# A change to a kernel

A Trainium2 kernel in raw Bass. Each change is traced through the code before it is run; then its result is given, and at the end why.

## The inputs

From the reference program:

~~~python
D_MODEL = 1024
BATCH = 1
SEQ = 2048
DEPTH = 2
DEC_BATCH = 8
DEC_SEQ = 16
PAST_LEN = 256
CHUNK = 64
N_A_LAYERS = DEPTH // 2
N_B_LAYERS = DEPTH - N_A_LAYERS
CONV_WIDTH = 3
D_CONV = D_MODEL
N_HEADS = 16
HEAD_DIM = 64
D_ATTN = N_HEADS * HEAD_DIM
Q_BLOCK = 128
EPS = 1e-6
kernel_name = "yoco_shortconv_stickbreaking_step"
_drawn_inputs = setup_inputs
def setup_inputs(seed: int = 0) -> dict:
    key = jax.random.key(seed)
    ks = jax.random.split(key, 20)
    f32 = jnp.float32
    nrm = lambda k, shape, s: jax.random.normal(k, shape, f32) * s
    return {
        "x_prompt": nrm(ks[0], (BATCH, SEQ, D_MODEL), 1.0),
        "x_sample": nrm(ks[1], (DEC_BATCH, DEC_SEQ, D_MODEL), 1.0),
        "state_conv": nrm(ks[2], (N_A_LAYERS, DEC_BATCH, CONV_WIDTH - 1, D_CONV), 1.0),
        "cache_k": nrm(ks[3], (DEC_BATCH, PAST_LEN, N_HEADS, HEAD_DIM), 1.0),
        "cache_v": nrm(ks[4], (DEC_BATCH, PAST_LEN, N_HEADS, HEAD_DIM), 1.0),
        "a_norm_pre": 1.0 + nrm(ks[5], (N_A_LAYERS, D_MODEL), 0.02),
        "a_w_in": nrm(ks[6], (N_A_LAYERS, D_MODEL, 4 * D_CONV), D_MODEL ** -0.5),
        "a_conv_w": nrm(ks[7], (N_A_LAYERS, CONV_WIDTH, D_CONV), CONV_WIDTH ** -0.5),
        "a_w_out": nrm(ks[8], (N_A_LAYERS, D_CONV, D_MODEL), D_CONV ** -0.5),
        "a_norm_post": 1.0 + nrm(ks[9], (N_A_LAYERS, D_MODEL), 0.02),
        "kv_norm": 1.0 + nrm(ks[10], (D_MODEL,), 0.02),
        "w_k": nrm(ks[11], (D_MODEL, D_ATTN), D_MODEL ** -0.5),
        "w_v": nrm(ks[12], (D_MODEL, D_ATTN), D_MODEL ** -0.5),
        "b_norm_pre": 1.0 + nrm(ks[13], (N_B_LAYERS, D_MODEL), 0.02),
        "b_w_in": nrm(ks[14], (N_B_LAYERS, D_MODEL, 2 * D_ATTN), D_MODEL ** -0.5),
        "b_w_out": nrm(ks[15], (N_B_LAYERS, D_ATTN, D_MODEL), D_ATTN ** -0.5),
        "b_norm_post": 1.0 + nrm(ks[16], (N_B_LAYERS, D_MODEL), 0.02),
    }
def setup_inputs(seed=0):
    import zlib
    import numpy as np
    out = dict(_drawn_inputs(seed))
    spreads = {}
    factors = {'a_norm_post': 3.278, 'kv_norm': 2.886, 'b_norm_pre': 4.149, 'b_norm_post': 4.945}
    for name, (base, spread) in spreads.items():
        noise = np.random.default_rng([zlib.crc32(name.encode()), seed]).standard_normal(out[name].shape)
        drawn = base * np.exp(spread * noise) if base else spread * noise
        out[name] = __import__('jax').numpy.asarray(drawn.astype(out[name].dtype))
    for name, factor in factors.items():
        out[name] = (out[name] * factor).astype(out[name].dtype)
    return out
~~~

## The kernel

This version passes the check below. Parts that the changes do not touch are left out, as marked.

~~~python
import concourse.bass as bass
from concourse import mybir
from contextlib import ExitStack
import numpy as np
F32 = mybir.dt.float32
F32R = mybir.dt.float32r
ALU = mybir.AluOpType
ACT = mybir.ActivationFunctionType
P = 128
D = 1024
KT = D // P
SEQ = 2048
NB, NQ = 8, 16
# ... lines 14 to 16 left out
H, HD = 16, 64
SCALE = HD ** -0.5
EPS = 1e-6
CW = 3
GROUPS = [(0, 512), (512, 512), (1024, 384), (1408, 384), (1792, 384)]
NG = len(GROUPS)
PAIRS = 7
QT = SEQ // P
QG = 4
NGQ = QT // QG
MASKED = -1e30
def nothing(*_):
    pass
def token_tiles(eng, first, second, third=nothing):
# ... lines 31 to 48 left out
def apart(eng, passed):
    eng.sem_inc(passed, 1)
def make_tools(nc, ctx):
    def sb(name, shape, dt=F32):
        return ctx.enter_context(nc.sbuf_tensor(name, shape, dt))
# ... lines 54 to 56 left out
    def sem(name):
        sems.append(nc.alloc_semaphore(name))
# ... lines 59 to 66 left out
def phase_norm_in(nc, x_prompt, x_sample, ident, xh, xl):
    with ExitStack() as ctx:
        sb, pb, sem, sem2 = make_tools(nc, ctx)
# ... lines 70 to 83 left out
        def _(sp):
            def load(j, s):
                sp.wait_ge(xs_ready[s], j)
                if is_sample(j, s):
                    src = x_sample
                else:
                    src = x_prompt[bass.ds((2 * j + s) * P, P), :]
                sp.dma_start(x_in[:, s, :], src).then_inc(x_loaded[s], 16)
            token_tiles(sp, load, nothing)
        @block.scalar
        def _(act):
# ... lines 95 to 109 left out
        def _(dve):
            dve.memset(epsb[:, :], EPS).then_inc(eps_set, 1)
            def scale(j, s):
# ... lines 113 to 118 left out
            def low(j, s):
                at = bass.ds((2 * j + s) * P, P)
                dve.wait_ge(hi_done[s], j + 1)
                dve.tensor_tensor(xl[:, :, at], ps[:, s, :, :], xh[:, :, at].bitcast(F32),
                                  ALU.subtract).then_inc(lo_done[s], 1)
            token_tiles(dve, scale, low)
        @block.tensor
        def _(pe):
            def turn(j, s):
                pe.wait_ge(xs_ready[s], j + 1)
                pe.wait_ge(lo_done[s], j)
                for kt in range(KT):
                    mm = pe.transpose(ps[:, s, kt, :], xs[:, s, kt * P:(kt + 1) * P], ident[:, :])
                mm.then_inc(turned[s], 1)
            token_tiles(pe, turn, nothing)
def weight_stream(pool, n_iter, order, gains, raw, wh, wl, raw_loaded, scaled, hi_ready, w_ready, mm_done, passed):
    pool.wait_ge(*gains)
    with pool.Fori(0, n_iter) as c:
        for m, (view, gain) in enumerate(order):
# ... lines 138 to 140 left out
            apart(pool, passed)
# ... lines 142 to 150 left out
def project(pe, out, w_h, w_l, x_h, x_l, a, n):
    for kt in range(KT):
        r = slice(a, a + n)
        pe.matmul(out, w_h[:, kt, :], x_h[:, kt, r], start=(kt == 0), stop=False)
        pe.matmul(out, w_h[:, kt, :], x_l[:, kt, r], start=False, stop=False)
        mm = pe.matmul(out, w_l[:, kt, :], x_h[:, kt, r], start=False, stop=(kt == KT - 1))
    return mm
def phase_conv(nc, w_in, a_gain, conv_w, state_conv, ident, xh, xl, y_t, conv_p, conv_s):
    with ExitStack() as ctx:
        sb, pb, sem, sem2 = make_tools(nc, ctx)
# ... lines 161 to 167 left out
        u = sb("c_u", [P, 2 + SEQ])
# ... lines 169 to 188 left out
        blocks = [1, 2, 3, 0]
        w_v = w_in.rearrange("(kt p) (m c f) -> p kt m c f", p=P, m=4, f=P)
        tail = SEQ - GROUPS[-1][0]
        @block.sync
        def _(sp):
# ... lines 194 to 199 left out
            with sp.Fori(0, KT) as c:
                sp.wait_ge(evac[B], NG * (c + 2))
                sp.dma_start(y_t[bass.ds(c * P, P), :], sz[:, :]).then_inc(y_stored, 16)
# ... lines 203 to 208 left out
        def _(pool):
            weight_stream(pool, KT, [(lambda c, b=b: w_v[:, :, b, c, :], gain[:, :]) for b in blocks],
                          (consts, 16 * (2 + CW)), raw, wh, wl, raw_loaded, scaled, hi_ready, w_ready, mm_done, passed)
        @block.tensor
        def _(pe):
            pe.wait_ge(consts, 16 * (2 + CW))
            for c in range(KT):
                mm = pe.transpose(pm[:, 0, c * 16:(c + 1) * 16], st_rows[:, c * P:(c + 1) * P],
                                  ident[0:NB * 2, 0:NB * 2])
            mm.then_inc(st_turned, 1)
            with pe.Fori(0, KT) as c:
                for m in range(4):
                    s = m % 2
                    pe.wait_ge(w_ready[s], 2 * c + m // 2 + 1)
                    for g, (a, n) in enumerate(GROUPS):
                        pe.wait_ge(evac[(m - 1) % 4], NG * c + g + 1)
                        mm = project(pe, pg[g][:, 0:n], wh[s], wl[s], xh, xl, a, n)
                        mm.then_inc(mm_done[m], 1)
            pe.wait_ge(edge_done, 2 * KT)
            for c in range(KT):
                mm = pe.transpose(pm[0:18, c // 4, (c % 4) * P:(c % 4 + 1) * P], edge[:, c, :], ident[:, :])
            mm.then_inc(e_turned, 1)
        @block.scalar
        def _(act):
# ... lines 233 to 235 left out
            with act.Fori(0, KT) as c:
                for g, (a, n) in enumerate(GROUPS):
# ... lines 238 to 241 left out
                for g, (a, n) in enumerate(GROUPS):
# ... lines 243 to 249 left out
        def _(dve):
# ... lines 251 to 253 left out
            t_s = t[:, SEQ:T].rearrange("p (b q) -> p b q", q=NQ)
            with dve.Fori(0, KT) as c:
# ... lines 256 to 259 left out
                for g, (a, n) in enumerate(GROUPS):
                    dve.wait_ge(mm_done[HH], NG * c + g + 1)
                    dve.wait_ge(evac[C], NG * c + g + 1)
                    np_ = n if g < NG - 1 else tail
                    op = dve.tensor_tensor(u[:, 2 + a:2 + a + np_], pg[g][:, 0:np_], cg[:, a:a + np_], ALU.mult)
                    if g == NG - 1:
                        op = dve.tensor_tensor(
                            us[:, :, 2:2 + NQ], pg[g][:, np_:n].rearrange("p (b q) -> p b q", q=NQ),
                            cg[:, SEQ:T].rearrange("p (b q) -> p b q", q=NQ), ALU.mult)
# ... lines 269 to 273 left out
                dve.tensor_copy(edge[:, c, 0:2], u[:, SEQ:SEQ + 2]).then_inc(edge_done, 1)
                dve.tensor_copy(edge[:, c, 2:18].rearrange("p (b w) -> p b w", w=2),
                                us[:, :, NQ:NQ + 2]).then_inc(edge_done, 1)
                dve.tensor_scalar(t[:, 0:SEQ], u[:, 0:SEQ], cw[:, 0:1], None, ALU.mult).then_inc(taps, 1)
                dve.tensor_scalar(t_s, us[:, :, 0:NQ], cw[:, 0:1], None, ALU.mult).then_inc(taps, 1)
                dve.wait_ge(taps, 5 * c + 2)
                dve.scalar_tensor_tensor(t[:, 0:SEQ], u[:, 1:1 + SEQ], cw[:, 1:2], t[:, 0:SEQ],
# ... lines 281 to 284 left out
                dve.scalar_tensor_tensor(t[:, 0:SEQ], u[:, 2:2 + SEQ], cw[:, 2:3], t[:, 0:SEQ],
# ... lines 286 to 289 left out
                for g, (a, n) in enumerate(GROUPS):
# ... lines 291 to 293 left out
                for g, (a, n) in enumerate(GROUPS):
# ... lines 295 to 298 left out
def phase_out(nc, tag, parts, w_out, post_gain, x_prompt, x_sample, ident, out_prompt, out_sample, x32):
    with ExitStack() as ctx:
        sb, pb, sem, sem2 = make_tools(nc, ctx)
# ... lines 302 to 318 left out
        pt = pb(tag + "pt", [P, 2, KT, P])
# ... lines 320 to 330 left out
        norms = 2 if x32 is not None else 1
        @block.sync
        def _(sp):
# ... lines 334 to 338 left out
            def load(j, s):
                at = bass.ds((2 * j + s) * P, P)
                sp.wait_ge(y_lo[s], j)
                for i, v in enumerate(views):
                    sp.dma_start(y_in[:, s, i, :, :], v[:, :, at]).then_inc(y_loaded[s], 16)
                sp.wait_ge(summed[s], j)
                src = x_sample if is_sample(j, s) else x_prompt[bass.ds((2 * j + s) * P, P), :]
                sp.dma_start(x_in[:, s, :], src).then_inc(x_loaded[s], 16)
            token_tiles(sp, load, nothing)
        @block.gpsimd
        def _(pool):
            def store(j, s):
                pool.wait_ge(summed[s], j + 1)
                apart(pool, passed)
                dst = out_sample if is_sample(j, s) else out_prompt[bass.ds((2 * j + s) * P, P), :]
                pool.dma_start(dst, xn[:, s, :]).then_inc(stored[s], 16)
            token_tiles(pool, nothing, store)
# ... lines 356 to 358 left out
        def _(act):
# ... lines 360 to 369 left out
            def rms(src, j, s, k):
# ... lines 371 to 373 left out
                act.activation(std[:, s, k:k + 1], ss[:, s, k:k + 1], ACT.Sqrt, scale=1.0 / D,
                               bias=epsb[:, :]).then_inc(std_ready[s], 1)
            def tail(j, s):
                act.wait_ge(mm_done[s], j + 1)
                rms(ph[:, s, :], j, s, 0)
                if x32 is not None:
                    act.wait_ge(summed[s], j + 1)
                    rms(xn[:, s, :], j, s, 1)
            def keep(j, s):
                if x32 is not None:
                    act.wait_ge(turned[s], j + 1)
                    act.activation(x32[:, :, bass.ds((2 * j + s) * P, P)], pt[:, s, :, :],
                                   ACT.Copy).then_inc(kept[s], 1)
            act.wait_ge(consts, 17)
            token_tiles(act, split, tail, keep)
        @block.vector
        def _(dve):
# ... lines 391 to 409 left out
            def tail(j, s):
                inverse(j, s, 0)
                dve.wait_ge(stored[s], 16 * j)
                dve.scalar_tensor_tensor(xn[:, s, :], ph[:, s, :], rstd[:, s, 0:1], gain[:, :],
                                         ALU.mult, ALU.mult).then_inc(normed[s], 1)
                dve.wait_ge(normed[s], j + 1)
                dve.wait_ge(x_loaded[s], 16 * (j + 1))
                dve.tensor_tensor(xn[:, s, :], xn[:, s, :], x_in[:, s, :], ALU.add).then_inc(summed[s], 1)
                if x32 is not None:
                    inverse(j, s, 1)
                    dve.wait_ge(turned[1 - s], j + s)
                    dve.tensor_scalar(xs[:, :], xn[:, s, :], rstd[:, s, 1:2], None, ALU.mult).then_inc(scaled, 1)
            dve.wait_ge(consts, 17)
            token_tiles(dve, split, tail)
        @block.tensor
        def _(pe):
            pe.wait_ge(w_lo, KT)
            def multiply(j, s):
                pe.wait_ge(y_lo[s], j + 1)
                pe.wait_ge(normed[s], j)
                for n in range(2):
                    r = slice(n * 512, (n + 1) * 512)
                    for kt in range(KT):
# ... lines 433 to 435 left out
                        mm = pe.matmul(o, yl[s][:, kt, :], wh[:, kt, r], start=False, stop=(kt == KT - 1))
                mm.then_inc(mm_done[s], 1)
            def turn(j, s):
                if x32 is not None:
                    pe.wait_ge(scaled, 2 * j + s + 1)
                    pe.wait_ge(kept[s], j)
                    for kt in range(KT):
                        mm = pe.transpose(pt[:, s, kt, :], xs[:, kt * P:(kt + 1) * P], ident[:, :])
                    mm.then_inc(turned[s], 1)
            token_tiles(pe, multiply, turn)
def phase_qkvz(nc, w_k, w_v, w_qz, kv_gain, b_gain, ident, x32, xl, qh_t, ql_t, kh_t, kl_t, sz_t,
               k_prompt, v_prompt, k_sample, v_sample):
    with ExitStack() as ctx:
        sb, pb, sem, sem2 = make_tools(nc, ctx)
# ... lines 450 to 459 left out
        rows = sb("q_rows", [P, 2, 4, P])
        pg = [pb(f"q_pg{g}", [P, 512]) for g in range(NG)]
        pt = pb("q_pt", [P, 2, 4, P])
        raw_loaded, scaled, hi_ready, w_ready = (
            sem2("q_raw_loaded"), sem2("q_scaled"), sem2("q_hi_ready"), sem2("q_w_ready"))
        passed, passed_sp = sem("q_passed"), sem("q_passed_sp")
# ... lines 466 to 471 left out
        K, V, Q, Z = range(4)
# ... lines 473 to 475 left out
        def uses(kinds, m, g):
            n = [(mm, gg) for mm in kinds for gg in range(NG)]
            s = (NG * m + g) % 2
            same = [x for x in n if (NG * x[0] + x[1]) % 2 == s]
            return s, len(same), same.index((m, g))
        @block.sync
        def _(sp):
# ... lines 483 to 485 left out
            def rows_out(c, m, g):
# ... lines 487 to 489 left out
                apart(sp, passed_sp)
                out_p, out_s = ((k_prompt, k_sample), (v_prompt, v_sample))[m]
                nt, np_ = n // P, (min(a + n, SEQ) - a) // P
                cols = bass.ds(c * P, P)
                sp.dma_start(out_p[a:a + np_ * P, cols].rearrange("(i p) f -> p i f", p=P),
                             rows[:, s, 0:np_, :]).then_inc(rows_stored[s], 16)
                if np_ < nt:
                    sp.dma_start(out_s[:, cols], rows[:, s, np_, :]).then_inc(rows_stored[s], 16)
                else:
                    sp.sem_inc(rows_stored[s], 16)
            with sp.Fori(0, KT) as c:
                at = bass.ds(c * P, P)
                for m in (K, V, Q, Z):
                    for g, (a, n) in enumerate(GROUPS):
                        if m in (K, Q):
                            s, per, k = uses((K, Q), m, g)
                            for part, done, dst in ((hi, high, (kh_t, qh_t)), (lo, low, (kl_t, ql_t))):
                                sp.wait_ge(done[s], per * c + k + 1)
                                sp.dma_start(dst[m == Q][at, a:a + n], part[:, s, 0:n].bitcast(F32))\
                                  .then_inc(hl_stored[s], 16)
                        if m == Z:
                            s, per, k = uses((Z,), m, g)
                            sp.wait_ge(gated, NG * (c + 1) + g + 1)
                            sp.dma_start(sz_t[at, a:a + n], gate[:, s, 0:n]).then_inc(gate_stored[s], 16)
# ... lines 514 to 522 left out
        def _(pool):
# ... lines 524 to 527 left out
        def _(pe):
            pe.wait_ge(x_lo, NG)
            def turn(c, m, g):
# ... lines 531 to 533 left out
                for i in range(GROUPS[g][1] // P):
                    mm = pe.transpose(pt[:, s, i, :], full[:, s, i * P:(i + 1) * P], ident[:, :])
                mm.then_inc(turned[s], 1)
            def bank_read(c, m, g):
                if m == K:
                    pe.wait_ge(gated, NG * c + g + 1)
                else:
                    kinds, done = ((K, Q), low) if m - 1 in (K, Q) else ((K, V), whole)
                    s, per, k = uses(kinds, m - 1, g)
                    pe.wait_ge(done[s], per * c + k + 1)
            with pe.Fori(0, KT) as c:
                for m in range(4):
                    s = m % 2
                    pe.wait_ge(w_ready[s], 2 * c + m // 2 + 1)
                    for g, (a, n) in enumerate(GROUPS):
                        bank_read(c, m, g)
                        mm = project(pe, pg[g][:, 0:n], wh[s], wl[s], xh, xl, a, n)
                        mm.then_inc(mm_done[m], 1)
                        if m in (K, V) and g >= 1:
                            turn(c, m, g - 1)
                        if m in (V, Q) and g == 0:
                            turn(c, m - 1, NG - 1)
        def rows_copy(act, c, m, g):
# ... lines 557 to 560 left out
            act.activation(rows[:, s, 0:nt, :], pt[:, s, 0:nt, :], ACT.Copy).then_inc(rowed[s], 1)
        @block.scalar
        def _(act):
            for g, (a, n) in enumerate(GROUPS):
                act.activation(xh[:, :, a:a + n], x32[:, :, a:a + n], ACT.Copy).then_inc(x_hi, 1)
            with act.Fori(0, KT) as c:
                for m in range(4):
                    for g, (a, n) in enumerate(GROUPS):
# ... lines 569 to 586 left out
        def _(dve):
            for g, (a, n) in enumerate(GROUPS):
                dve.wait_ge(x_hi, g + 1)
                dve.tensor_tensor(xl[:, :, a:a + n], x32[:, :, a:a + n], xh[:, :, a:a + n].bitcast(F32),
                                  ALU.subtract).then_inc(x_lo, 1)
            dve.sem_inc(gated, NG)
            with dve.Fori(0, KT) as c:
                for m in (K, Q):
                    for g, (a, n) in enumerate(GROUPS):
                        s, per, k = uses((K, Q), m, g)
                        if m == K:
                            ws, wper, wk = uses((K, V), m, g)
                            dve.wait_ge(whole[ws], wper * c + wk + 1)
                            dve.wait_ge(hl_stored[s], 32 * (per * c + k))
                            dve.tensor_copy(hi[:, s, 0:n], pg[g][:, 0:n]).then_inc(high[s], 1)
                        dve.wait_ge(high[s], per * c + k + 1)
                        dve.wait_ge(hl_stored[s], 32 * (per * c + k))
                        dve.tensor_tensor(lo[:, s, 0:n], pg[g][:, 0:n], hi[:, s, 0:n].bitcast(F32),
                                          ALU.subtract).then_inc(low[s], 1)
Z_W = 1024
ORDER = list(reversed(range(NGQ)))
PIECES = [(i, p, min(p + Z_W, (i + 1) * P)) for g in ORDER for i in range(QG * g, QG * (g + 1))
          for p in reversed(range(0, (i + 1) * P, Z_W))]
BLOCKS = [(g, kb) for g in ORDER for kb in range(QG * (g + 1))]
N_PIECE, N_BLOCK = len(PIECES), len(BLOCKS)
POOL_TILES = (0, 1)
def piece_uses(n):
    return sum(PIECES[m][0] % 2 == PIECES[n][0] % 2 for m in range(n))
# ... lines 615 to 629 stand in the diff
        q2 = [sb(f"a_q{s}", [P, SEQ], F32R) for s in range(2)]
        kh2 = [sb(f"a_kh{s}", [P, SEQ], F32R) for s in range(2)]
# ... lines 632 to 638 stand in the diff
        atl = [sb(f"a_atl{s}", [P, QG * P], F32R) for s in range(4)]
        o_sb = sb("a_o", [P, 2, QG * P])
        pz = pb("a_pz", [P, 2, Z_W])
        pt = pb("a_pt", [P, 2, QG * P])
        po = pb("a_po", [P, 2, QG * P])
        passed, passed_sp = sem("a_passed"), sem("a_passed_sp")
        qk_loaded, v_loaded = sem2("a_qk_loaded"), sem2("a_v_loaded")
        v_hi, v_ready = sem2("a_v_hi"), sem2("a_v_ready")
        z_ready, z_used = sem2("a_z_ready"), sem2("a_z_used")
        scanned, weighted, one_set = sem2("a_scanned"), sem2("a_weighted"), sem("a_one_set")
        t_ready, at_hi, at_ready, av_done = (sem2("a_t_ready"), sem2("a_at_hi", 4), sem2("a_at_ready", 4),
                                             sem2("a_av_done", 4))
        o_read, o_stored = sem2("a_o_read"), sem2("a_o_stored")
        block = ctx.enter_context(nc.Block())
# ... lines 653 to 686 stand in the diff
                rows = bass.ds((2 * pr + hh) * HD, HD)
                for dst, top, bottom in ((q2, qh_t, ql_t), (kh2, kh_t, kh_t), (kl2, kl_t, kl_t)):
                    sp.dma_start(dst[hh][0:HD, :].bitcast(F32), top[rows, 0:SEQ]).then_inc(qk_loaded[hh], 16)
                    sp.dma_start(dst[hh][HD:P, :].bitcast(F32), bottom[rows, 0:SEQ]).then_inc(qk_loaded[hh], 16)
            def load_v(pr, hh):
# ... lines 692 to 714 stand in the diff
        def _(pe):
            def score(pr, hh, n):
                i, p0, p1 = PIECES[n]
                if n == 0:
                    pe.wait_ge(qk_loaded[hh], 96 * (pr + 1))
                s = n % 2
                pe.wait_ge(z_used[s], (2 * pr + hh) * per_z + n // 2)
                for r0 in range(p0, p1, 512):
                    r1 = min(r0 + 512, p1)
                    o = pz[:, s, r0 - p0:r1 - p0]
                    lhs = q2[hh][:, i * P:(i + 1) * P]
                    pe.matmul(o, lhs, kh2[hh][:, r0:r1], start=True, stop=False)
                    if r1 == (i + 1) * P:
                        pe.matmul(pz[:, s, r1 - P - p0:r1 - p0], identr[:, :], maskr[:, :],
                                  start=False, stop=False)
                    mm = pe.matmul(o, lhs, kl2[hh][:, r0:r1], start=False, stop=True)
                mm.then_inc(z_ready[s], 1)
            def multiply(pr, hh, b):
                g, kb = BLOCKS[b]
                c0, s = max(0, kb - QG * g) * P, b % 4
                if kb == 0:
                    pe.wait_ge(o_read[g % 2], group_uses(pr, hh, g))
                pe.wait_ge(at_ready[s], (2 * pr + hh) * per_at + b // 4 + 1)
                o = po[:, g % 2, c0:QG * P]
                last = kb == QG * (g + 1) - 1
                pe.matmul(o, v2[hh][:, kb, :, :], ath[s][:, c0:], start=(kb == 0), stop=False,
                          skip_group_check=True)
                pe.matmul(o, v2[hh][:, kb, :, :], atl[s][:, c0:], start=False, stop=last,
                          skip_group_check=True).then_inc(av_done[s], 1)
            def value(pr, hh, b):
                g, kb = BLOCKS[b]
                if b == 0:
                    pe.wait_ge(v_ready[hh], pr + 1)
                if kb == 0:
                    for i in (QG * g + 2, QG * g + 3):
                        pe.wait_ge(weighted[i % 2], (2 * pr + hh) * per_i + tile_uses(i))
# ... lines 751 to 757 stand in the diff
                    multiply(pr, hh, b - 2)
                elif hh == 1:
                    multiply(pr, 0, N_BLOCK + b - 2)
            def tail(pr, hh, g):
# ... lines 762 to 781 stand in the diff
                g, kb = BLOCKS[b]
                c0, s = max(0, kb - QG * g) * P, b % 4
                act.wait_ge(t_ready[b % 2], (2 * pr + hh) * (N_BLOCK // 2) + b // 2 + 1)
                act.wait_ge(av_done[s], (2 * pr + hh) * per_at + b // 4)
                act.activation(ath[s][:, c0:], pt[:, b % 2, c0:], ACT.Copy).then_inc(at_hi[s], 1)
            def tail(pr, hh, g):
# ... lines 788 to 798 stand in the diff
        def _(dve):
            def score(pr, hh, n):
                i, p0, p1 = PIECES[n]
                s, at = i % 2, SEQ - (i + 1) * P
                dve.wait_ge(z_used[n % 2], (2 * pr + hh) * per_z + n // 2 + 1)
                if p1 == (i + 1) * P:
                    dve.wait_ge(weighted[s], (2 * pr + hh) * per_i + piece_uses(n))
                    start = 1.0
                else:
                    dve.wait_ge(scanned[s], (2 * pr + hh) * per_i + piece_uses(n))
                    start = prod[:, s, at + p1:at + p1 + 1]
                back = keep[:, s, p0:p1][:, ::-1]
                dve.tensor_tensor_scan(prod[:, s, at + p0:at + p1][:, ::-1], back, back, start,
                                       ALU.mult, ALU.bypass).then_inc(scanned[s], 1)
                if i % QG not in POOL_TILES:
                    weight(dve, pr, hh, n)
            def value(pr, hh, b):
                g, kb = BLOCKS[b]
                c0, s = max(0, kb - QG * g) * P, b % 4
# ... lines 818 to 828 stand in the diff
                if PIECES[n][0] % QG in POOL_TILES:
                    weight(pool, pr, hh, n)
            def split_v(pr, hh):
                pool.wait_ge(v_loaded[hh], 16 * (pr + 1))
                apart(pool, passed)
                pool.tensor_copy(v2[hh][:, :, 0, :], v_in[:, hh, :, :]).then_inc(v_hi[hh], 1)
# ... lines 835 to 853 stand in the diff
        sb, pb, sem, sem2 = make_tools(nc, ctx)
        NK, HH, KB = PAST + NQ, H // 2, PAST // P
        q_all = sb("s_q", [P, H, P])
        knh = sb("s_knh", [P, H, P], F32R)
        knl = sb("s_knl", [P, H, P], F32R)
        q_pad = [sb(f"s_q_pad{s}", [P, HH * (P + NQ)], F32R) for s in range(2)]
        k_in = sb("s_k_in", [P, KB, H, 2, HD])
        v_in = sb("s_v_in", [P, KB, D])
        vn_in = sb("s_vn_in", [NQ, D])
        kth = sb("s_kth", [P, H, PAST], F32R)
        ktl = sb("s_ktl", [P, H, PAST], F32R)
        v2 = sb("s_v2", [P, KB, H, 2, HD], F32R)
        vn2 = sb("s_vn2", [NQ, H, 2, HD], F32R)
        a = sb("s_a", [P, 2, NK])
        keep = sb("s_keep", [P, 2, NK])
        prod = sb("s_prod", [P, 2, NK + 1])
        ath = [sb(f"s_ath{s}", [P, KB + 1, P], F32R) for s in range(2)]
        atl = [sb(f"s_atl{s}", [P, KB + 1, P], F32R) for s in range(2)]
        o_sb = sb("s_o", [P, H, P])
        pz = pb("s_pz", [P, 2, 512])
        pt = pb("s_pt", [P, 2, 4, P])
        po = pb("s_po", [P, H, P])
        loaded, k_loaded, v_loaded = sem("s_loaded"), sem("s_k_loaded"), sem("s_v_loaded")
        zeroed, q_set = sem("s_zeroed"), sem2("s_q_set")
        k_turned, k_hi, k_lo = sem2("s_k_turned"), sem2("s_k_hi"), sem2("s_k_lo")
        v_hi, v_lo = sem("s_v_hi"), sem("s_v_lo")
        z_ready, z_used, scanned, weighted = sem2("s_z_ready"), sem2("s_z_used"), sem2("s_scanned"), sem2("s_weighted")
        a_turned, at_hi, at_lo, av_done = sem2("s_a_turned"), sem2("s_at_hi"), sem2("s_at_lo"), sem2("s_av_done")
        o_read, o_stored = sem("s_o_read"), sem("s_o_stored")
        block = ctx.enter_context(nc.Block())
        NROUND = KB * H // 4
        new = slice(SEQ, T)
        head_major = lambda ap: ap[:, new].rearrange("(h d) t -> d h t", d=HD)
        @block.sync
        def _(sp):
            for dst, top, bottom in ((q_all, qh_t, ql_t), (knh, kh_t, kh_t), (knl, kl_t, kl_t)):
                for part, src in ((slice(0, HD), top), (slice(HD, P), bottom)):
                    d = dst[part, :, :] if dst is q_all else dst[part, :, :].bitcast(F32)
                    sp.dma_start(d, head_major(src)).then_inc(loaded, 16)
            with sp.Fori(0, NB) as b:
                sp.wait_ge(k_turned[1], NROUND // 2 * b)
                for twin in range(2):
                    for kb in range(KB):
                        sp.dma_start(k_in[:, kb, :, twin, :],
                                     cache_k[b, kb * P:(kb + 1) * P, :].rearrange("p (h d) -> p h d", d=HD))\
                          .then_inc(k_loaded, 16)
                sp.wait_ge(v_lo, 2 * b)
                sp.dma_start(v_in[:, :, :], cache_v[b, :, :].rearrange("(kb p) n -> p kb n", p=P))\
                  .then_inc(v_loaded, 16)
                sp.dma_start(vn_in[:, :], v_sample[bass.ds(b * NQ, NQ), :]).then_inc(v_loaded, 16)
            sp.wait_ge(o_read, 4)
            for part, dst in ((slice(0, HD), oa_t), (slice(HD, P), ob_t)):
                sp.dma_start(head_major(dst), o_sb[part, :, :]).then_inc(o_stored, 16)
            sp.wait_ge(o_stored, 32)
        @block.tensor
        def _(pe):
            pe.wait_ge(loaded, 96)
            with pe.Fori(0, NB) as b:
                pe.wait_ge(k_loaded, 32 * KB * (b + 1))
                for r in range(NROUND):
                    s, kb = r % 2, r // (H // 4)
# ... lines 915 to 917 left out
                    for i in range(4):
                        h = (4 * r + i) % H
                        mm = pe.transpose(pt[:, s, i, :], k_in[:, kb, h, :, :], ident[:, :])
                    mm.then_inc(k_turned[s], 1)
                for f in range(2):
# ... lines 923 to 927 left out
                    for j in range(HH):
                        o = pz[:, f, 0:PAST]
                        pe.matmul(o, lhs[j], kth[:, HH * f + j, :], start=(j == 0), stop=False)
                        pe.matmul(o, lhs[j], ktl[:, HH * f + j, :], start=False, stop=(j == HH - 1))
                    for j in range(HH):
                        o = pz[:, f, PAST:NK]
                        at = bass.ds(b * NQ, NQ)
                        pe.matmul(o, lhs[j], knh[:, HH * f + j, at], start=(j == 0), stop=False)
                        pe.matmul(o, lhs[j], knl[:, HH * f + j, at], start=False, stop=False)
                    pe.matmul(o, identr[:, :], mask_r[:, :], start=False, stop=True).then_inc(z_ready[f], 1)
                for f in range(2):
                    pe.wait_ge(weighted[f], b + 1)
                    for kb in range(KB):
                        pe.transpose(pt[:, f, kb, :], a[:, f, kb * P:(kb + 1) * P], ident[:, :])
                    pe.transpose(pt[0:NQ, f, KB, :], a[:, f, PAST:NK], ident[:, :]).then_inc(a_turned[f], 1)
                pe.wait_ge(v_lo, 2 * (b + 1))
                for f in range(2):
                    pe.wait_ge(at_lo[f], 2 * (b + 1))
                    for j in range(HH):
                        h = HH * f + j
                        o = po[:, h, bass.ds(b * NQ, NQ)]
                        c = slice(j * NQ, (j + 1) * NQ)
                        for kb in range(KB):
                            pe.matmul(o, v2[:, kb, h, :, :], ath[f][:, kb, c], start=(kb == 0), stop=False)
                            pe.matmul(o, v2[:, kb, h, :, :], atl[f][:, kb, c], start=False, stop=False)
                        pe.matmul(o, vn2[:, h, :, :], ath[f][0:NQ, KB, c], start=False, stop=False)
                        mm = pe.matmul(o, vn2[:, h, :, :], atl[f][0:NQ, KB, c], start=False, stop=True)
                    mm.then_inc(av_done[f], 1)
        @block.scalar
        def _(act):
            with act.Fori(0, NB) as b:
                for r in range(NROUND):
                    s, kb, h0 = r % 2, r // (H // 4), (4 * r) % H
                    act.wait_ge(k_turned[s], NROUND // 2 * b + r // 2 + 1)
                    if r == 0:
                        act.wait_ge(z_ready[1], b)
                    act.activation(kth[:, h0:h0 + 4, kb * P:(kb + 1) * P], pt[:, s, :, :],
                                   ACT.Copy).then_inc(k_hi[s], 1)
                act.wait_ge(v_loaded, 32 * (b + 1))
                act.wait_ge(av_done[1], b)
                split = lambda ap: ap.rearrange("p kb (h d) -> p (kb h) d", d=HD)
                act.activation(v2[:, :, :, 0, :].rearrange("p kb h d -> p (kb h) d"), split(v_in[:, :, :]),
                               ACT.Copy).then_inc(v_hi, 1)
                act.activation(vn2[:, :, 0, :], vn_in[:, :].rearrange("p (h d) -> p h d", d=HD),
                               ACT.Copy).then_inc(v_hi, 1)
                for f in range(2):
                    act.wait_ge(z_ready[f], b + 1)
                    act.wait_ge(a_turned[f], b)
                    act.activation(a[:, f, :], pz[:, f, 0:NK], ACT.Sigmoid, scale=SCALE)
                    act.wait_ge(scanned[f], b)
                    act.activation(keep[:, f, :], pz[:, f, 0:NK], ACT.Sigmoid, scale=-SCALE)\
                       .then_inc(z_used[f], 1)
                for f in range(2):
                    act.wait_ge(a_turned[f], b + 1)
                    act.wait_ge(av_done[f], b)
                    act.activation(ath[f][:, 0:KB, :], pt[:, f, 0:KB, :], ACT.Copy).then_inc(at_hi[f], 1)
                    act.activation(ath[f][0:NQ, KB, :], pt[0:NQ, f, KB, :], ACT.Copy).then_inc(at_hi[f], 1)
            act.wait_ge(av_done[1], NB)
            for n in range(4):
                act.activation(o_sb[:, 4 * n:4 * n + 4, :], po[:, 4 * n:4 * n + 4, :], ACT.Copy)\
                   .then_inc(o_read, 1)
        @block.vector
        def _(dve):
            for f in range(2):
                dve.memset(q_pad[f][:, :].bitcast(F32), 0.0).then_inc(zeroed, 1)
                dve.memset(prod[:, f, NK:NK + 1], 1.0).then_inc(zeroed, 1)
            dve.wait_ge(zeroed, 4)
            dve.wait_ge(loaded, 96)
            with dve.Fori(0, NB) as b:
                for f in range(2):
                    dve.wait_ge(z_ready[f], b)
                    dve.tensor_copy(q_pad[f][:, :].rearrange("p (j r) -> p j r", r=P + NQ)[:, :, 0:NQ],
                                    q_all[:, HH * f:HH * (f + 1), bass.ds(b * NQ, NQ)]).then_inc(q_set[f], 1)
                for r in range(NROUND):
                    s, kb, h0 = r % 2, r // (H // 4), (4 * r) % H
                    at = slice(kb * P, (kb + 1) * P)
                    dve.wait_ge(k_hi[s], NROUND // 2 * b + r // 2 + 1)
                    dve.tensor_tensor(ktl[:, h0:h0 + 4, at], pt[:, s, :, :],
                                      kth[:, h0:h0 + 4, at].bitcast(F32), ALU.subtract).then_inc(k_lo[s], 1)
                dve.wait_ge(v_hi, 2 * (b + 1))
                split = lambda ap: ap.rearrange("p kb (h d) -> p (kb h) d", d=HD)
                part = lambda i: v2[:, :, :, i, :].rearrange("p kb h d -> p (kb h) d")
                dve.tensor_tensor(part(1), split(v_in[:, :, :]), part(0).bitcast(F32), ALU.subtract)\
                   .then_inc(v_lo, 1)
                dve.tensor_tensor(vn2[:, :, 1, :], vn_in[:, :].rearrange("p (h d) -> p h d", d=HD),
                                  vn2[:, :, 0, :].bitcast(F32), ALU.subtract).then_inc(v_lo, 1)
                for f in range(2):
                    dve.wait_ge(z_used[f], b + 1)
                    dve.wait_ge(weighted[f], b)
                    dve.tensor_tensor_scan(prod[:, f, 0:NK][:, ::-1], keep[:, f, :][:, ::-1],
# ... lines 1018 to 1020 left out
                    dve.tensor_tensor(a[:, f, :], a[:, f, :], prod[:, f, 1:NK + 1], ALU.mult)\
                       .then_inc(weighted[f], 1)
                for f in range(2):
                    dve.wait_ge(at_hi[f], 2 * (b + 1))
                    dve.tensor_tensor(atl[f][:, 0:KB, :], pt[:, f, 0:KB, :], ath[f][:, 0:KB, :].bitcast(F32),
                                      ALU.subtract).then_inc(at_lo[f], 1)
                    dve.tensor_tensor(atl[f][0:NQ, KB, :], pt[0:NQ, f, KB, :],
                                      ath[f][0:NQ, KB, :].bitcast(F32), ALU.subtract).then_inc(at_lo[f], 1)
def build(nc, x_prompt, x_sample, state_conv, cache_k, cache_v, a_norm_pre, a_w_in, a_conv_w, a_w_out,
# ... lines 1030 to 1032 left out
    heads = lambda ap: ap.rearrange("b t h d -> (b t) (h d)")
    xp, xsm, yp, ysm = flat(x_prompt), flat(x_sample), flat(y_prompt), flat(y_sample)
    kp, vp, ks, vs = heads(k_prompt), heads(v_prompt), heads(k_sample), heads(v_sample)
    def scratch(name, shape):
        return nc.dram_tensor(name, shape, F32, kind="Internal").ap()
    y_t, qh_t, ql_t, kh_t, kl_t, sz_t, oa_t, ob_t = (
        scratch(n, [D, T]) for n in ("y_t", "qh_t", "ql_t", "kh_t", "kl_t", "sz_t", "oa_t", "ob_t"))
    x1 = scratch("x1", [T, D])
    with ExitStack() as ctx:
        sb, pb, sem, sem2 = make_tools(nc, ctx)
# ... lines 1043 to 1049 left out
        with nc.Block() as block:
            @block.sync
            def _(sp):
# ... lines 1053 to 1055 left out
            def _(dve):
# ... lines 1057 to 1060 left out
        with ExitStack() as act_ctx:
# ... lines 1062 to 1064 left out
            with nc.sbuf_tensor("a_xh", [P, KT, T], F32R) as xh:
# ... lines 1066 to 1070 left out
            phase_out(nc, "f_", [y_t], a_w_out[0], a_norm_post[0], xp, xsm, ident,
                      x1[0:SEQ, :], x1[SEQ:T, :], x32)
            phase_qkvz(nc, w_k, w_v, b_w_in[0], kv_norm, b_norm_pre[0], ident, x32, at_slab("b_xl", F32R),
                       qh_t, ql_t, kh_t, kl_t, sz_t, kp, vp, ks, vs)
        phase_attend(nc, qh_t, ql_t, kh_t, kl_t, vp, ident, identr, maskr, oa_t, ob_t)
        phase_attend_sample(nc, qh_t, ql_t, kh_t, kl_t, cache_k.rearrange("b t h d -> b t (h d)"),
                            cache_v.rearrange("b t h d -> b t (h d)"), vs, ident, identr, mask_sr, oa_t, ob_t)
        phase_out(nc, "g_", [oa_t, ob_t, sz_t], b_w_out[0], b_norm_post[0], x1[0:SEQ, :], x1[SEQ:T, :], ident,
# ... lines 1079 to 1081 left out
_OUTS = [(1, SEQ, D), (NB, NQ, D), (1, 1, 2, D), (1, NB, 2, D), (1, SEQ, H, HD), (1, SEQ, H, HD),
         (NB, NQ, H, HD), (NB, NQ, H, HD)]
def kernel(**inputs):
# ... lines 1085 to 1092 left out
    args = [nc.dram_tensor("in_" + n, a.shape, F32, kind="ExternalInput").ap() for n, a in arrays.items()]
    args += [nc.dram_tensor(f"out_{i}", s, F32, kind="ExternalOutput").ap() for i, s in enumerate(_OUTS)]
    build(nc, *args)
    r = run_bass_kernel_spmd(nc, [{"in_" + n: a for n, a in arrays.items()}], core_ids=[0])
    return tuple(r.results[0][f"out_{i}"] for i in range(len(_OUTS)))
~~~

## The check

Each version is built for the chip and then run in the instruction-level simulator with its race detector on. The run must end, and the outputs must be finite and agree with the reference within bounds. A version can fail by a data race, a semaphore race, a deadlock, NaN or inf, wrong values, a read of memory that it has not written, or a refusal by the build. The simulator fills memory that was never written with NaN and refuses most reads of bytes that still belong to an earlier tile.

## Change 1, to the kernel above

~~~diff
--- before.py
+++ after.py
@@ -615,15 +615,17 @@
 def tile_uses(i):
     last = max(n for n, x in enumerate(PIECES) if x[0] == i)
     return piece_uses(last) + 1
-def merged(g, with_scores):
-    blocks = [b for b, x in enumerate(BLOCKS) if x[0] == g]
-    pieces = [n for n, x in enumerate(PIECES) if x[0] // QG == (g - 1) % NGQ] if with_scores else []
-    out, done = [], 0
-    for k, n in enumerate(pieces):
-        upto = 2 + k * (len(blocks) - 4) // (len(pieces) - 1)
-        out += [("value", b) for b in blocks[done:upto]] + [("score", n)]
-        done = max(done, upto)
-    return out + [("value", b) for b in blocks[done:]]
+LEAD = 10000
+PE_LEAD, DVE_LEAD = LEAD + 1000, LEAD - 1500
+def cycle(lead):
+    total = sum(p1 - p0 for _, p0, p1 in PIECES)
+    items = [(b * total / N_BLOCK, "value", b, 0) for b in range(N_BLOCK)]
+    at = 0
+    for n, (_, p0, p1) in enumerate(PIECES):
+        early = at < lead
+        items.append((at - lead + total * early, "score", n, int(early)))
+        at += p1 - p0
+    return [x[1:] for x in sorted(items)]
 def phase_attend(nc, qh_t, ql_t, kh_t, kl_t, v_prompt, ident, identr, maskr, oa_t, ob_t):
     with ExitStack() as ctx:
         sb, pb, sem, sem2 = make_tools(nc, ctx)
@@ -632,7 +634,7 @@
         kl2 = [sb(f"a_kl{s}", [P, SEQ], F32R) for s in range(2)]
         v_in = sb("a_v_in", [P, 2, QT, HD])
         v2 = [sb(f"a_v{s}", [P, QT, 2, HD], F32R) for s in range(2)]
-        a = sb("a_a", [P, 2, QG, SEQ])
+        a = [sb(f"a_a{g}", [P, QG, QG * P * (g + 1)]) for g in range(NGQ)]
         keep = sb("a_keep", [P, 2, SEQ])
         prod = sb("a_prod", [P, 2, SEQ + 1])
         ath = [sb(f"a_ath{s}", [P, QG * P], F32R) for s in range(4)]
@@ -653,34 +655,32 @@
         NPAIR = H // 2
         group_end = [BLOCKS.index((g, QG * (g + 1) - 1)) // 4 + 1 for g in range(NGQ)]
         per_z, per_i, per_at = N_PIECE // 2, N_PIECE // 2, N_BLOCK // 4
+        ENDS = {BLOCKS.index((g, QG * (g + 1) - 1)): g for g in range(1, NGQ)}
         def group_uses(pr, hh, g):
             return (2 * pr + hh) * (NGQ // 2) + ORDER.index(g) // 2
-        def heads(step, last):
-            for hh in range(2):
-                for g in ORDER:
-                    nxt = (0, hh, g - 1) if g else (0, 1, NGQ - 1) if hh == 0 else (1, 0, NGQ - 1)
-                    step(hh, g, None if last and nxt[0] else nxt)
-        def all_heads(eng, prologue, step):
-            prologue()
+        def all_heads(eng, lead, score, value=nothing, tail=nothing):
+            def pair(pr, last):
+                for hh in range(2):
+                    for what, n, ahead in cycle(lead):
+                        if what == "value":
+                            value(pr, hh, n)
+                            if n - 3 in ENDS:
+                                tail(pr, hh, ENDS[n - 3])
+                            if n == 2 and hh == 1:
+                                tail(pr, 0, 0)
+                        elif not ahead:
+                            score(pr, hh, n)
+                        elif hh == 0:
+                            score(pr, 1, n)
+                        elif not last:
+                            score(pr + 1, 0, n)
+                tail(pr, 1, 0)
+            for what, n, ahead in cycle(lead):
+                if ahead:
+                    score(0, 0, n)
             with eng.Fori(0, NPAIR - 1) as pr:
-                heads(lambda hh, g, nxt: step(pr, hh, g, nxt), False)
-            heads(lambda hh, g, nxt: step(NPAIR - 1, hh, g, nxt), True)
-        def interleaved(score, value, tail, tail_late=True):
-            def step(pr, hh, g, nxt):
-                for k, (what, n) in enumerate(merged(g, nxt is not None)):
-                    if what == "value":
-                        value(pr, hh, n)
-                    else:
-                        score(pr + nxt[0], nxt[1], n)
-                    if k == 2 and tail_late and (hh, g) != (0, NGQ - 1):
-                        tail(pr, *((hh, g + 1) if g < NGQ - 1 else (0, 0)))
-                if not tail_late or (hh, g) == (1, 0):
-                    tail(pr, hh, g)
-            return step
-        def first_scores(score):
-            for n, (i, _, _) in enumerate(PIECES):
-                if i // QG == NGQ - 1:
-                    score(0, 0, n)
+                pair(pr, False)
+            pair(NPAIR - 1, True)
         @block.sync
         def _(sp):
             def load(pr, hh):
@@ -692,23 +692,26 @@
                 cols = bass.ds((2 * pr + hh) * HD, HD)
                 sp.dma_start(v_in[:, hh, :, :], v_prompt[:, cols].rearrange("(b p) d -> p b d", p=P))\
                   .then_inc(v_loaded[hh], 16)
-            def prologue():
+            def pair(pr, last):
                 for hh in range(2):
-                    load(0, hh)
-                    load_v(0, hh)
-            def step(pr, hh, g, nxt):
-                if g == 0 and not (isinstance(pr, int) and pr == NPAIR - 1):
-                    sp.wait_ge(z_ready[1], per_z * (2 * pr + hh + 1))
-                    load(pr + 1, hh)
-                    sp.wait_ge(v_ready[hh], pr + 1)
-                    apart(sp, passed_sp)
-                    load_v(pr + 1, hh)
-                sp.wait_ge(o_read[g % 2], group_uses(pr, hh, g) + 1)
-                apart(sp, passed_sp)
-                rows, at = bass.ds((2 * pr + hh) * HD, HD), slice(g * QG * P, (g + 1) * QG * P)
-                sp.dma_start(oa_t[rows, at], o_sb[0:HD, g % 2, :]).then_inc(o_stored[g % 2], 16)
-                sp.dma_start(ob_t[rows, at], o_sb[HD:P, g % 2, :]).then_inc(o_stored[g % 2], 16)
-            all_heads(sp, prologue, step)
+                    for g in ORDER:
+                        sp.wait_ge(o_read[g % 2], group_uses(pr, hh, g) + 1)
+                        apart(sp, passed_sp)
+                        rows, at = bass.ds((2 * pr + hh) * HD, HD), slice(g * QG * P, (g + 1) * QG * P)
+                        sp.dma_start(oa_t[rows, at], o_sb[0:HD, g % 2, :]).then_inc(o_stored[g % 2], 16)
+                        sp.dma_start(ob_t[rows, at], o_sb[HD:P, g % 2, :]).then_inc(o_stored[g % 2], 16)
+                        if g == NGQ - 1 and not last:
+                            sp.wait_ge(z_ready[1], per_z * (2 * pr + hh + 1))
+                            load(pr + 1, hh)
+                            sp.wait_ge(v_ready[hh], pr + 1)
+                            apart(sp, passed_sp)
+                            load_v(pr + 1, hh)
+            for hh in range(2):
+                load(0, hh)
+                load_v(0, hh)
+            with sp.Fori(0, NPAIR - 1) as pr:
+                pair(pr, False)
+            pair(NPAIR - 1, True)
             for s in range(2):
                 sp.wait_ge(o_stored[s], 32 * H * NGQ // 2)
         @block.tensor
@@ -751,7 +754,7 @@
                 pe.wait_ge(at_ready[(b - 2) % 4], (2 * pr + hh) * per_at + (b - 2) // 4 + 1)
                 for i in range(max(kb, QG * g), QG * (g + 1)):
                     q = i - QG * g
-                    mm = pe.transpose(pt[:, b % 2, q * P:(q + 1) * P], a[:, g % 2, q, kb * P:(kb + 1) * P],
+                    mm = pe.transpose(pt[:, b % 2, q * P:(q + 1) * P], a[g][:, q, kb * P:(kb + 1) * P],
                                       ident[:, :])
                 mm.then_inc(t_ready[b % 2], 1)
                 if b >= 2:
@@ -762,20 +765,18 @@
                 if (hh, g) == (1, 0):
                     multiply(pr, hh, N_BLOCK - 2)
                     multiply(pr, hh, N_BLOCK - 1)
-            all_heads(pe, lambda: first_scores(score), interleaved(score, value, tail, tail_late=False))
+            all_heads(pe, PE_LEAD, score, value, tail)
         @block.scalar
         def _(act):
             def score(pr, hh, n):
                 i, p0, p1 = PIECES[n]
                 s, g = n % 2, i // QG
                 if p1 == (i + 1) * P:
-                    if g < NGQ - 2:
-                        act.wait_ge(av_done[3], (2 * pr + hh) * per_at + group_end[g + 2])
-                    elif not (isinstance(pr, int) and pr == 0 and hh == 0):
-                        act.wait_ge(av_done[3], (2 * pr + hh - 1) * per_at + group_end[g - 2])
+                    if ("score", n, 1) in cycle(LEAD) and not (isinstance(pr, int) and pr == 0 and hh == 0):
+                        act.wait_ge(av_done[3], (2 * pr + hh - 1) * per_at + group_end[g])
                     act.wait_ge(scanned[i % 2], (2 * pr + hh) * per_i + piece_uses(n))
                 act.wait_ge(z_ready[s], (2 * pr + hh) * per_z + n // 2 + 1)
-                act.activation(a[:, g % 2, i % QG, p0:p1], pz[:, s, 0:p1 - p0], ACT.Sigmoid, scale=SCALE)
+                act.activation(a[g][:, i % QG, p0:p1], pz[:, s, 0:p1 - p0], ACT.Sigmoid, scale=SCALE)
                 act.activation(keep[:, i % 2, p0:p1], pz[:, s, 0:p1 - p0], ACT.Sigmoid,
                                scale=-SCALE).then_inc(z_used[s], 1)
             def value(pr, hh, b):
@@ -788,11 +789,11 @@
                 act.wait_ge(av_done[3], (2 * pr + hh) * per_at + group_end[g])
                 act.wait_ge(o_stored[g % 2], 32 * (group_uses(pr, hh, g)))
                 act.activation(o_sb[:, g % 2, :], po[:, g % 2, :], ACT.Copy).then_inc(o_read[g % 2], 1)
-            all_heads(act, lambda: first_scores(score), interleaved(score, value, tail))
+            all_heads(act, LEAD, score, value, tail)
         def weight(eng, pr, hh, n):
             i, p0, p1 = PIECES[n]
             s, at = i % 2, SEQ - (i + 1) * P
-            piece = a[:, (i // QG) % 2, i % QG, p0:p1]
+            piece = a[i // QG][:, i % QG, p0:p1]
             eng.wait_ge(scanned[s], (2 * pr + hh) * per_i + piece_uses(n) + 1)
             eng.tensor_tensor(piece, piece, prod[:, s, at + p0 + 1:at + p1 + 1], ALU.mult).then_inc(weighted[s], 1)
         @block.vector
@@ -818,11 +819,9 @@
                 dve.wait_ge(at_hi[s], (2 * pr + hh) * per_at + b // 4 + 1)
                 dve.tensor_tensor(atl[s][:, c0:], pt[:, b % 2, c0:], ath[s][:, c0:].bitcast(F32),
                                   ALU.subtract).then_inc(at_ready[s], 1)
-            def prologue():
-                dve.memset(prod[:, :, SEQ:SEQ + 1], 1.0).then_inc(one_set, 1)
-                dve.wait_ge(one_set, 1)
-                first_scores(score)
-            all_heads(dve, prologue, interleaved(score, value, lambda *x: None))
+            dve.memset(prod[:, :, SEQ:SEQ + 1], 1.0).then_inc(one_set, 1)
+            dve.wait_ge(one_set, 1)
+            all_heads(dve, DVE_LEAD, score, value)
         @block.gpsimd
         def _(pool):
             def score(pr, hh, n):
@@ -835,19 +834,17 @@
                 pool.wait_ge(v_hi[hh], pr + 1)
                 pool.tensor_tensor(v2[hh][:, :, 1, :], v_in[:, hh, :, :], v2[hh][:, :, 0, :].bitcast(F32),
                                    ALU.subtract).then_inc(v_ready[hh], 1)
-            def tail(pr, hh, g):
-                if g == 1:
+            def value(pr, hh, b):
+                if b == N_BLOCK // 2:
                     if hh == 0:
                         pool.wait_ge(av_done[3], (2 * pr) * per_at)
                         split_v(pr, 1)
                     elif not (isinstance(pr, int) and pr == NPAIR - 1):
                         pool.wait_ge(av_done[3], (2 * pr + 1) * per_at)
                         split_v(pr + 1, 0)
-            def prologue():
-                split_v(0, 0)
-                pool.wait_ge(one_set, 1)
-                first_scores(score)
-            all_heads(pool, prologue, interleaved(score, lambda *x: None, tail))
+            split_v(0, 0)
+            pool.wait_ge(one_set, 1)
+            all_heads(pool, DVE_LEAD, score, value)
 def phase_attend_sample(nc, qh_t, ql_t, kh_t, kl_t, cache_k, cache_v, v_sample, ident, identr, mask_r,
                         oa_t, ob_t):
     with ExitStack() as ctx:
~~~

### Trace

1. The hunks in order.
 - `merged` goes; `LEAD`, `PE_LEAD`, `DVE_LEAD` and `cycle(lead)` come: each engine sorts its value and score items by its own lead.
 - `a` changes from `[P, 2, QG, SEQ]` to four tensors, one per group, of width `QG * P * (g + 1)`.
 - `heads`, `interleaved` and `first_scores` go; `ENDS` and a new `all_heads(eng, lead, score, value, tail)` come.
 - SP: `prologue`/`step` become `pair`; `load` for the next pair moves to after the stores of group 3. Semaphores `o_read`, `z_ready`, `v_ready`, `passed_sp`.
 - PE reads `a[g][:, q, ...]` and uses `PE_LEAD`.
 - ACT: the `av_done[3]` wait now uses `group_end[g]` of the previous head, for early pieces only; writes `a[g]`.
 - `weight` indexes `a[i // QG]`.
 - DVE: the memset and `one_set` wait stand ahead of `all_heads(dve, DVE_LEAD, ...)`.
 - Pool: `split_v` moves to `b == N_BLOCK // 2`; scores run with `DVE_LEAD`.

2. Space. `a` grows from 65536 to 8192 × (1+2+3+4) = 81920 bytes per partition. The phase holds: `q2`, `kh2`, `kl2` 49152; `v_in` 8192; `v2` 16384; `a` 81920; `keep` 16384; `prod` 16392; `ath` and `atl` 16384; `o_sb` 4096. The sum is 208904. The Trainium skill gives about 208 KiB usable, 212992 bytes. The difference is 4088 bytes, and `ident`, `identr` and `maskr`, used as 128-wide operands, take about 1536 of it. The lines that allocate the constants are left out; what the printed lines show fits.

3. Shapes. Tile i of group g has width (i+1)·128, at most 512(g+1), so `a[g][:, i % QG, p0:p1]` stays inside. PE reads `kb*P:(kb+1)*P` only for i ≥ kb, so every such column is written by ACT and then weighted. The operands keep their engines and memories; no index leaves its tensor.

4. The tables. `PIECES` has 24 entries: n0–n7 for tiles 12–15, n8–n15 for tiles 8–11 (two each), n16–n19 for tiles 4–7, n20–n23 for tiles 0–3. Sizes total 17408. Start offsets `at` needed below: n11 8832, n13 10240, n15 11776, n16 12800, n17 13440, n18 14208, n19 15104, n20 16128, n21 16256, n22 16512, n23 16896. `N_BLOCK` is 40, so value b sorts at 435.2·b; value 14 at 6092.8, value 15 at 6528, value 16 at 6963.2.

5. Leads. ACT uses 10000, so n0–n12 are early (n12 starts at 9856). PE uses 11000 and has n0–n13 early. DVE and Pool use 8500 and have n0–n9 early (n10 starts at 8576). The wait guard `("score", n, 1) in cycle(LEAD)` is evaluated with ACT's own lead.

6. Does ACT overwrite `a[g]` while PE still reads the previous head's copy? An early n0 of the next head sorts on ACT at 0 − 10000 + 17408 = 7408 and waits for `group_end[3]` = 15//4+1 = 4 on `av_done[3]`, which block 15 gives. PE issues `multiply(15)` within value 17, whose transposes of blocks up to 17 precede it. Each multiply of block b follows the transposes of b, so reads are over. Early n8 waits for 7, given by block 27. Non-early n13–n23 sort after the previous head's values on the ACT queue, and ACT's last values wait on `t_ready` of those transposes. Covered.

7. Does PE find its weights in time? Value 16 of group 2 needs tiles 10 and 11, finished by DVE at n15, position 11776 − 8500 = 3276, below 6963. Group 1 needs n19 at 6604, below 12186. These orders agree.

8. Can ACT, ahead of DVE by 1500, be blocked by DVE? ACT's first piece of each tile keeps `act.wait_ge(scanned[i % 2], (2 * pr + hh) * per_i + piece_uses(n))`: the previous tile of the same parity must have been scanned out of `keep[:, i % 2]`. Only DVE's `score` raises `scanned`. DVE in turn holds at `dve.wait_ge(at_hi[s], (2 * pr + hh) * per_at + b // 4 + 1)` in each value, raised by ACT's `value`. A cycle needs an ACT score, before ACT value b, that waits for a DVE scan sorted after DVE value b.

9. Run for head 0. n14 (tile 11): ACT 1264, needs n11 at DVE 332; fine. n16 (tile 4): ACT 2800, needs n13 at 1740; fine. n17: ACT 3440, needs n15 at 3276; fine. n18 (tile 6): ACT 4208, needs n16 at 4300; the last value before either is value 9 at 3916.8 and value 10 is at 4352, so DVE reaches the scan; fine. n19: ACT 5104, needs n17 at 4940; fine. n20 (tile 0): ACT 6128, needs n18 at 5708; fine.

10. n21 is `(1, 0, 256)`, ACT position 6256. `piece_uses(21)` counts odd-tile pieces before it: tiles 13, 15, 9, 11 give eight, tiles 5 and 7 give two, so the wait is `scanned[1] >= 10`. The tenth is n19 (tile 7), which DVE sorts at 15104 − 8500 = 6604. DVE's value 15 sorts at 6528, ahead of it. That value waits for `at_hi[3] >= 4`, the increments of blocks 3, 7, 11 and 15. ACT issues value 15 at 6528, after n21 at 6256.

11. So ACT's queue reads value 14, n20, n21, n22, value 15; DVE's reads value 15, n19. ACT stands at n21 for DVE's n19; DVE stands at value 15 for ACT's value 15. Is there another source for either semaphore? `scanned[1]` comes only from the DVE scan, and `at_hi[3]` only from the ACT copy in `value`. The Trainium skill states that the ScalarE and VectorE queues are strict FIFO, so neither item passes the other. This is met in the first head, with `pr` 0 and `hh` 0, on every schedule.

12. The remaining places, briefly. Pool's `split_v(pr, 1)` waits for the previous head's values before rewriting `v2[1]`. SP's reload waits `z_ready[1]` at 12·(2pr+hh+1), that is, all scores of the head read `q2`. `weight` on Pool and DVE keeps its `scanned` wait. None of these gives a fault ahead of the stop.

13. Forecast: the run stalls in the first head with ACT at n21 and DVE at value 15, independent of timing. The space sum is close but fits on the printed lines, and no race appears sooner. Deadlock is the expected first failure.

Verdict before the run: it deadlocks (chance of passing: 4 in 100).

### Result

The version deadlocked.

~~~text
DeadlockException: Deadlock detected!
simulate(): machine quiescent with 30 timeline(s) still parked — deadlock:
  core 0 I-3152: parked on SemWait { wait: SyncWait { sync_type: semaphore, id: 136, ant_name: Some("a_o_read1"), wait_mode: sem_ge_reg, wait_value: None, wait_reg: Some("SP_tmp_3149") }, receive_overhead_ns: 0 }
  core 0 I-3564: parked on SemWait { wait: SyncWait { sync_type: semaphore, id: 114, ant_name: Some("a_z_used0"), wait_mode: sem_ge_reg, wait_value: None, wait_reg: Some("PE_tmp_3561") }, receive_overhead_ns: 29 }
  core 0 I-5321: parked on SemWait { wait: SyncWait { sync_type: semaphore, id: 122, ant_name: Some("a_t_ready1"), wait_mode: sem_ge_reg, wait_value: None, wait_reg: Some("Activation_tmp_5313") }, receive_overhead_ns: 4 }
  core 0 I-6424: parked on SemWait { wait: SyncWait { sync_type: semaphore, id: 124, ant_name: Some("a_at_hi1"), wait_mode: sem_ge_reg, wait_value: None, wait_reg: Some("DVE_tmp_6419") }, receive_overhead_ns: 7 }
[cut]
~~~

## Trying a fix

The message, cut after four lines, parks PE on `a_z_used0`, ACT on `a_t_ready1` and DVE on `a_at_hi1`, not at step 11's places. With `PE_LEAD` 11000, PE sorts n22 at 5512, before value 13 at 5657.6. n22 reuses the bank of n20, which ACT sorts at 6128, behind value 13. ACT's value 13 needs PE's: a cycle; DVE waits for ACT. Step 11's cycle, from `DVE_LEAD` 8500, lies behind it, and n22 and n23 likewise need later scans of n20 and n21. Both offsets on the `PE_LEAD, DVE_LEAD` line must stay below the smallest distance between pieces that reuse a buffer: 16512 − 16128 = 384. Offsets of 200 keep each engine's own lead.

~~~diff
--- before.py
+++ after.py
@@ -617,5 +617,5 @@
     return piece_uses(last) + 1
 LEAD = 10000
-PE_LEAD, DVE_LEAD = LEAD + 1000, LEAD - 1500
+PE_LEAD, DVE_LEAD = LEAD + 200, LEAD - 200
 def cycle(lead):
     total = sum(p1 - p0 for _, p0, p1 in PIECES)
~~~

PE n22 now sorts at 6312, after ACT n20 at 6128; DVE n20 sorts at 6328, before ACT n22 at 6512. Every bank reuse and scan reuse, the wrap to the next head included, spans at least 384, so 200 each way leaves one common order. Early sets become n0–n12, n0–n12 and n0–n11; ACT's guards and all sizes stay unchanged. What remains is a race or left-out line that the stall hid, which seems unlikely. Chance of passing: 84 in 100.

The patched version passed the check.

The pass bears out that the two offsets of 200 close the stall; the patched version was not run on a chip. It cures the fault and gives up most of PE's lead and DVE's lag. Neither offset ran alone. "Must stay below" is too strong: 384 suffices, but 400 would still leave no value between the paired pieces.

## Why change 1 failed

The rule comes from the waits: an engine may run ahead of another by no more pieces than their shared buffers hold, wherever a value stands between. Before the change PE, ACT, DVE and Pool walked one `merged` order. A chip would hang too: the waits are the code's own, the Trainium skill gives ScalarE strict FIFO, and TensorE reorders only LDWEIGHTS.

The trace in hindsight. Deadlock was the right verdict, for the wrong first cause: the cycle of steps 10 and 11 is real, but an earlier one masked it. Step 11's "ACT stands at n21 for DVE's n19", "DVE stands at value 15 for ACT's value 15" and "met in the first head ... on every schedule" are false, since ACT and DVE both stop in value 13. Step 13 repeats it with "ACT at n21 and DVE at value 15".

Step 8 tested ACT against DVE alone, and step 12's "remaining places" omit PE's `z_used` wait.

The second cycle's arithmetic holds (6256, 6528, 6604). The patched version lacks it: DVE's n19 sorts at 15104 − 9800 = 5304, before ACT's n21. Step 2's claim that the space fits rested on left-out constants; the build accepted it.

To carry over. When each engine's issue order is shifted by its own lead, test every pair joined by a buffer's free semaphore, PE to ACT as well as ACT to DVE, at the smallest pieces. A lead in columns can exceed two buffers there.
